# A change to a kernel

A Trainium2 kernel in raw Bass. Each change is traced through the code before it is run; then its result is given, and at the end why.

## The inputs

From the reference program:

~~~python
D_MODEL = 1024
BATCH = 1
SEQ = 1024
DEPTH = 2
GRID_W = 64
CTX_LEN = 256
EPS = 1e-6
ROPE_THETA = 10000.0
Q_BLOCK = 128
MIX_HALF = D_MODEL // 2
A_HEAD_DIM = 64
A_HEADS = MIX_HALF // A_HEAD_DIM
A_KV_HEADS = A_HEADS // 4
A_GROUP = A_HEADS // A_KV_HEADS
B_NOPE_DIM = 64
B_ROPE_DIM = 32
B_V_DIM = 64
B_HEADS = MIX_HALF // B_V_DIM
B_Q_RANK = D_MODEL // 4
B_KV_RANK = D_MODEL // 8
C_WIDTH = MIX_HALF
C_ORDER = 2
C_SHORT_K = 3
C_POS_EMB = 33
C_FILTER_HIDDEN = 64
C_DECAY_TARGET = 1e-2
C_DECAY_FRAC_SHORT = 0.3
C_DECAY_FRAC_LONG = 1.5
D_INNER = MIX_HALF
D_HEAD_DIM = 64
D_HEADS = D_INNER // D_HEAD_DIM
D_GROUPS = 2
D_STATE = 128
D_CONV_K = 3
D_CHUNK = 128
FF_HIDDEN = 4 * D_MODEL
A_SCALE = A_HEAD_DIM ** -0.5
B_SCALE = (B_NOPE_DIM + B_ROPE_DIM) ** -0.5
EVEN_KV_SIZES = (A_KV_HEADS * A_HEAD_DIM, A_KV_HEADS * A_HEAD_DIM, B_KV_RANK, B_ROPE_DIM)
EVEN_Q_SIZES = (A_HEADS * A_HEAD_DIM, B_Q_RANK)
EVEN_KV_COLS = sum(EVEN_KV_SIZES)
ODD_Z = D_INNER
~~~

The reference program's inputs, by name, type and shape:

~~~text
x: float32 [1, 1024, 1024]
c: float32 [1, 1024]
ctx: float32 [1, 256, 1024]
c_ctx: float32 [1024]
ada_w: float32 [2, 1024, 6144]
ada_b: float32 [2, 6144]
norm_g: float32 [2, 4, 1024]
ff_w1: float32 [2, 1024, 4096]
ff_w2: float32 [2, 4096, 1024]
at_w_in: float32 [1, 1024, 1184]
at_w_out: float32 [1, 1024, 1024]
ga_q_norm: float32 [1, 64]
ga_k_norm: float32 [1, 64]
ml_q_norm: float32 [1, 256]
ml_kv_norm: float32 [1, 128]
ml_w_q_up: float32 [1, 256, 768]
ml_w_kv_up: float32 [1, 128, 1024]
lc_w_in: float32 [1, 1024, 3088]
lc_w_out: float32 [1, 1024, 1024]
hy_short_w: float32 [1, 3, 1536]
hy_short_b: float32 [1, 1536]
hy_w1: float32 [1, 33, 64]
hy_b1: float32 [1, 64]
hy_w2: float32 [1, 64, 64]
hy_b2: float32 [1, 64]
hy_w3: float32 [1, 64, 2048]
hy_freq: float32 [1, 64]
hy_skip: float32 [1, 2, 512]
mb_conv_w: float32 [1, 3, 1024]
mb_conv_b: float32 [1, 1024]
mb_a_log: float32 [1, 2, 8]
mb_dt_bias: float32 [1, 2, 8]
mb_d_skip: float32 [1, 8]
mb_norm: float32 [1, 512]
~~~

## The kernel

This version passes the check below. Parts that the changes do not touch are left out, as marked.

~~~python
from contextlib import ExitStack, contextmanager
import math
import numpy as np
import concourse.bass as bass
from concourse import mybir
F32 = mybir.dt.float32
F32R = mybir.dt.float32r
ACT = mybir.ActivationFunctionType
ALU = mybir.AluOpType
AX = mybir.AxisListType
P = 128
D = 1024
KT = D // P
LAT, CTX = 1024, 256
TOK = LAT + CTX
CHUNKS = [(0, 512), (512, 512), (1024, 256)]
# ... lines 17 to 23 left out
B_NOPE, B_ROPE, B_V, B_HEADS = 64, 32, 64, 8
# ... lines 25 to 27 left out
KTILES = TOK // P
SQUARES_AT = 5
SHIFT_A, SCALE_A, GATE_A, SHIFT_M, SCALE_M, GATE_M = range(6)
VEC = {}
# ... lines 32 to 39 left out
def tile(nc, mem, name, shape, side="left", dtype=F32):
    return mem.enter_context(nc.sbuf_tensor(name, shape, dtype, side=side, allow_name_mangling=True))
def tile_r(nc, mem, name, shape, side="left"):
# ... lines 43 to 46 left out
    sems = [nc.alloc_semaphore(f"{n}_{len(STAGES)}") for n in names.split()]
# ... lines 48 to 51 left out
def vec(g, name, i=0, n=1):
    at = VEC[name][0] + i
# ... lines 54 to 61 left out
        self.sel_in, self.made, self.copied, self.turned, self.biased, self.folded = sems[3:]
# ... lines 63 to 65 left out
        self.src, self.sel_src = d["ada_w"], d["group_selector"]
# ... lines 67 to 80 left out
        s, bank = i % self.SLOTS, self.banks[i % len(self.banks)]
# ... lines 82 to 124 left out
def opening(nc, g, d):
    RING, NEEDED = 4, 4
    spans = CHUNKS
    C = len(spans)
# ... lines 129 to 262 left out
    def __init__(self, nc, mem, sems, product, after, shape=(KT, P)):
        self.raw_in, (self.rounded, self.split) = sems[:2], sems[2:]
        self.product, self.after = product, after
# ... lines 266 to 290 left out
def project_attention(nc, g, d, sc):
    TILES = 5
    units = [(t, a, n) for t in range(TILES) for a, n in CHUNKS]
    U = len(units)
    C = len(CHUNKS)
    names = "raw_in0 raw_in1 w_rounded w_split tabs_in product raw_out squared meaned logged rstd normed rotated halves roped stored0 stored1"
    names += " ada_in0 ada_in1 ada_in2 sel_in made copied turned biased folded"
    with stage(nc, names) as (mem, sems):
# ... lines 299 to 303 left out
        by_head, swap = tile(nc, mem, "ones_by_head", [P, P]), tile(nc, mem, "swap_halves", [P, P])
# ... lines 305 to 411 left out
    with stage(nc, names) as (mem, sems):
# ... lines 413 to 430 left out
        with nc.Block() as block:
# ... lines 432 to 534 left out
            def _(dve):
# ... lines 536 to 539 left out
                for v, (gi, a, n) in enumerate(gunits):
# ... lines 541 to 544 left out
                    for ti in range(size):
                        i = last_of[v] + 1 - size + ti
                        name, at = groups[gi][2]
# ... lines 548 to 558 left out
    units = [(h, c, a, n) for h in range(B_HEADS) for c, (a, n) in enumerate(CHUNKS)]
    U = len(units)
# ... lines 561 to 648 left out
def attention(nc, g, sc, out):
# ... lines 650 to 652 left out
    S, B = len(steps), TOK // QB
# ... lines 654 to 666 left out
    use = {}
# ... lines 668 to 675 left out
    for kind in range(2):
        rows = slice(0, (P, B_DK)[kind])
        items = (((0, 0), (0, 1), (1, 0)), ((0, 0), (0, 1), (1, 0), (1, 1)))[kind]
        I = len(items)
        COPIES = (2, 1)[kind]
        names = "raw_in0 raw_in1 v_in0 v_in1 rounded split scores maxed exped inverse probs filled emptied"
        with stage(nc, names) as (mem, sems):
# ... lines 683 to 700 left out
            with nc.Block() as block:
                @block.sync
                def _(sp):
                    for pair in range(PAIRS):
                        for n in range(I):
# ... lines 706 to 708 left out
                            for c in range(COPIES):
                                at = rows if kind == 1 else slice(64 * c, 64 * c + 64)
# ... lines 711 to 770 left out
                def _(dve):
                    def split_item(pair, n):
# ... lines 773 to 775 left out
                        if which == 1:
                            low, high, at = k_lo, k_hi, rows
                        else:
                            low, high, at = q_lo, q_hi, (slice(64, P) if kind == 0 else rows)
# ... lines 780 to 840 left out
def out_and_mlp(nc, g, src, w_out, w_ff, x_from, x_mid, x_to, layer, norm_to, tokens):
    EIGHTHS, PIECES, HT, BANKS, TURNS, RING = 8, 8, 4, 6, 4, 4
    SUM_OUT, SUM_X = 6, 7
    spans = chunks_of(tokens)
    C = len(spans)
# ... lines 846 to 848 left out
    units = [(i, half) for i, (c, e, j) in enumerate(steps) for half in range(1 if e is None or j < HT else 2)]
    unit_of = {x: u for u, x in enumerate(units)}
    through = [unit_of.get((i, 1), unit_of[i, 0]) + 1 for i in range(N)]
# ... lines 852 to 861 left out
    JOBS = 2 * C
# ... lines 863 to 870 left out
    for q in range(JOBS):
        pace_1, pace_2 = (3, 4) if q == 0 else (1, 1)
        if q < C:
            spread = KT * q + KT + (q > 0)
            gate = spread + 1 if q == 0 else max(free, at_step(0, 0, 2))
        else:
            end = at_step(chunk[q], EIGHTHS - 1, PIECES - 1)
            for k in range(KT):
                put(square_at, end - 3 + k // 2 + (k % 2) if q == JOBS - 1 else end + 1 + k, (q, k))
            spread = end + 1 if q == JOBS - 1 else end + 10
# ... lines 881 to 887 left out
        last = gate + (KT - 1) // pace_1
# ... lines 889 to 903 left out
    with stage(nc, names) as (mem, sems):
# ... lines 905 to 917 left out
        high, low, out = g.high, g.low, src
# ... lines 919 to 929 left out
        with nc.Block() as block:
            @block.sync
            def _(sp):
# ... lines 933 to 947 left out
                def store_x(q):
                    a, n = spans[chunk[q]]
                    dst = x_mid if q < C else x_to
                    for half in range(2):
                        k = slice(HT * half, HT * half + HT)
                        sp.wait_ge(x_added, KT * q + HT * half + HT)
                        sp.dma_start(dst[:, k, a:a + n], out[:, k, a:a + n]).then_inc(x_stored[half], 16)
# ... lines 955 to 965 left out
            def _(pe):
# ... lines 967 to 1014 left out
                for i in range(END):
# ... lines 1016 to 1023 left out
                    for q in spread_out_at.get(i, ()):
# ... lines 1025 to 1028 left out
                        pe.matmul(g.ps[:, SUM_OUT, 0:n], g.ones[:], acc_out[:, q % 2, 0:n], start=True, stop=True).then_inc(spread_out, 1)
                    for q in spread_x_at.get(i, ()):
# ... lines 1031 to 1034 left out
                        pe.matmul(g.ps[:, SUM_X, 0:n], g.ones[:], acc_x[:, 0:n], start=True, stop=True).then_inc(spread_x, 1)
            @block.scalar
            def _(act):
                def round_weights(i):
# ... lines 1039 to 1043 left out
                    act.activation(w_hi[:, i % 2], raw[:, i % 2], ACT.Copy).then_inc(w_rounded, 1)
                def round_source(c, k):
                    a, n = spans[c]
                    act.activation(high[:, k, a:a + n], src[:, k, a:a + n], ACT.Copy).then_inc(src_rounded, 1)
# ... lines 1048 to 1057 left out
                def root(q, made, rs, n, sums, logged, rstd):
                    act.wait_ge(made, q + 1)
                    act.activation(rs, g.ps[:, sums, 0:n], ACT.Ln, bias=g.eps[:], scale=1.0 / D).then_inc(logged, 1)
                    act.wait_ge(logged, q + 1)
                    act.activation(rs, rs, ACT.Exp, scale=-0.5).then_inc(rstd, 1)
# ... lines 1063 to 1068 left out
                for i in range(END):
# ... lines 1070 to 1103 left out
                    if i < N and e is None:
                        u = unit_of[i, 0]
                        act.wait_ge(product, u + 1)
                        act.activation(out[:, j, a:a + n], g.ps[:, u % BANKS, 0:n], ACT.Copy).then_inc(copied, 1)
# ... lines 1108 to 1117 left out
            def _(dve):
                def split_weights(i):
# ... lines 1120 to 1122 left out
                    dve.tensor_tensor(w_lo[:, i % 2], raw[:, i % 2], w_hi[:, i % 2], ALU.subtract).then_inc(w_split, 1)
                def split_source(c, k):
                    a, n = spans[c]
                    dve.wait_ge(src_rounded, KT * c + k + 1)
                    dve.tensor_tensor(low[:, k, a:a + n], src[:, k, a:a + n], high[:, k, a:a + n], ALU.subtract).then_inc(src_split, 1)
                def split_norm(q, k):
# ... lines 1129 to 1131 left out
                    dve.scalar_tensor_tensor(out=low[:, k, b:b + m], in0=turn[:, v % TURNS, 0:m], scalar=mod(norms[q], norms[q][2], q, k),
                                             in1=high[:, k, b:b + m], op0=ALU.add, op1=ALU.subtract).then_inc(split, 1)
# ... lines 1134 to 1158 left out
                for i in range(END):
# ... lines 1160 to 1171 left out
                    if i < N and e is not None and j < HT:
# ... lines 1173 to 1177 left out
                        dve.tensor_tensor(hid_lo[:, j, 0:n], square[:, v % 2, 0:n], hid_hi[:, j, 0:n], ALU.subtract).then_inc(hid_split, 1)
# ... lines 1179 to 1219 left out
def project_mamba(nc, g, d, high, low, xbc, gate, dt, adt):
    TILES, Z_TILES, BANKS = 8, 4, 4
    units = [(t, a, n) for t in range(TILES) for a, n in CHUNKS]
    zunits = [(t, a, n) for t in range(Z_TILES) for a, n in CHUNKS[:2]]
    U, C = len(units), len(CHUNKS)
    WIDE = LAT + CTX + 4
    LAT_AT, CTX_AT = 1, LAT + 3
    names = ("raw_in0 raw_in1 w_rounded w_split w_dt dt_rounded dt_split dt_rows dt_copied product dt_product raw_out z_out padded conv conv_read dt_out steps "
             "magnitude decayed logged a_exp tapped")
    with stage(nc, names) as (mem, sems):
        w_sems, (w_dt, dt_rounded, dt_split, dt_rows, dt_copied, product, dt_product, raw_out, z_out, padded, conv, conv_read, dt_out, steps,
               magnitude, decayed, logged, a_exp, tapped) = sems[:4], sems[4:]
        ring = WeightRing(nc, mem, w_sems, product, [C * (t + 1) for t in range(TILES)] + [U + 2 * (t + 1) for t in range(Z_TILES)])
# ... lines 1233 to 1239 left out
        over_tiles = lambda ap: ap.unsqueeze(1).to_broadcast(T16)
        with nc.Block() as block:
            def silu_conv(act, t):
                act.wait_ge(conv, t + 1)
                act.activation(xbc[:, t, 0:LAT], acc[:, t % 2, LAT_AT:LAT_AT + LAT], ACT.Silu, bias=vec(g, "conv_b", t)).then_inc(conv_read, 1)
                act.activation(xbc[:, t, LAT:TOK], acc[:, t % 2, CTX_AT:CTX_AT + CTX], ACT.Silu, bias=vec(g, "conv_b", t)).then_inc(conv_read, 1)
# ... lines 1246 to 1251 left out
            def _(pe):
# ... lines 1253 to 1258 left out
                for u, (t, a, n) in enumerate(units):
# ... lines 1260 to 1276 left out
            def _(act):
                act.preload_act_table_set("natural_log_exp_and_others")
                act.wait_ge(w_dt, 16)
                act.activation(wdt_high[:], wdt[:], ACT.Copy).then_inc(dt_rounded, 1)
                ring.round_piece(act, 0)
                for c, (a, n) in enumerate(CHUNKS):
                    act.wait_ge(dt_rows, c + 1)
                    act.activation(dt_row[:, a:a + n], g.ps[0:16, 4 + c, 0:n], ACT.Copy).then_inc(dt_copied, 1)
                act.wait_ge(padded, 1)
                for u, (t, a, n) in enumerate(units):
# ... lines 1287 to 1291 left out
                    at = LAT_AT + a if a < LAT else CTX_AT + a - LAT
                    act.activation(raw[:, t % 2, at:at + n], g.ps[:, u % BANKS, 0:n], ACT.Copy).then_inc(raw_out, 1)
                    if u % C == C - 1 and t >= 1:
                        silu_conv(act, t - 1)
                    if u == 2 * C - 1:
# ... lines 1297 to 1299 left out
                        act.activation(ex[:], mag[:], ACT.Exp, scale=-1.0).then_inc(decayed, 1)
                        act.activation(rate[:], vec(g, "a_log", 0, 16), ACT.Exp).then_inc(a_exp, 1)
# ... lines 1302 to 1305 left out
                for u, (t, a, n) in enumerate(zunits):
                    if u % 2 == 0:
                        ring.round_piece(act, TILES + t + 1)
                    act.wait_ge(product, U + u + 1)
                    act.activation(gate[:, t, a:a + n], g.ps[:, 4 + u % 2, 0:n], ACT.Silu).then_inc(z_out, 1)
            @block.vector
            def _(dve):
                dve.wait_ge(dt_rounded, 1)
                dve.tensor_tensor(wdt_low[:], wdt[:], wdt_high[:], ALU.subtract).then_inc(dt_split, 1)
                ring.split_piece(dve, 0)
                dve.memset(raw[:], 0.0).then_inc(padded, 1)
                for t in range(TILES):
# ... lines 1318 to 1322 left out
                    if t == 2:
                        dve.wait_ge(decayed, 1)
                        dve.tensor_scalar(one_e[:], ex[:], 1.0, None, ALU.add).then_inc(steps, 1)
                    if t == 3:
# ... lines 1327 to 1343 left out
                        dve.tensor_tensor(adt[:], dt[:], over_tiles(rate[:]), ALU.mult).then_inc(steps, 1)
# ... lines 1345 to 1349 left out
                    dve.tensor_scalar(out, raw[:, t % 2, 0:n], tap(0), None, ALU.mult).then_inc(tapped, 1)
                    dve.wait_ge(tapped, 2 * t + 1)
                    dve.scalar_tensor_tensor(out=out, in0=raw[:, t % 2, 1:1 + n], scalar=tap(1), in1=out, op0=ALU.mult, op1=ALU.add).then_inc(tapped, 1)
                    dve.wait_ge(tapped, 2 * t + 2)
                    dve.scalar_tensor_tensor(out=out, in0=raw[:, t % 2, 2:2 + n], scalar=tap(2), in1=out, op0=ALU.mult, op1=ALU.add).then_inc(conv, 1)
                for t in range(TILES, TILES + Z_TILES):
                    ring.split_piece(dve, t + 1)
def scan_states(nc, g, d, xbc, gate, dt, adt, out):
    CH, H, HD, G = P, 8, 64, 2
    LATC, NC = LAT // CH, TOK // CH
    fwd = list(range(LATC, NC)) + list(range(LATC))
    bwd = list(range(NC - 1, LATC - 1, -1)) + list(range(LATC - 1, -1, -1))
    units = [(dr, c) for pair in zip(fwd, bwd) for dr, c in enumerate(pair)]
    U = len(units)
    ys = [u for u, (dr, c) in enumerate(units) if c < LATC]
    Y = {u: i for i, u in enumerate(ys)}
    first_y = {}
    for u in ys:
        first_y.setdefault(units[u][1], u)
    xt = tile(nc, out.mem, "x_tokens", [P, NC, H * HD])
    bt = tile(nc, out.mem, "b_tokens", [P, NC, G * P])
    tri = tile(nc, out.mem, "triangles", [P, 2, P])
    with stage(nc, "tri_in turned read_out") as (mem, (tri_in, turned, read_out)):
        jobs = [(c, kind) for c in range(NC) for kind in range(2)]
        with nc.Block() as block:
            @block.sync
            def _(sp):
                sp.dma_start(tri[:], d["triangles"]).then_inc(tri_in, 16)
                sp.wait_ge(tri_in, 16)
            @block.tensor
            def _(pe):
                for i, (c, kind) in enumerate(jobs):
                    if i >= 4:
                        pe.wait_ge(read_out, i - 3)
                    for t in range(4 if kind == 0 else 2):
                        mm = pe.transpose(g.ps[:, i % 4, t * P:(t + 1) * P], xbc[:, 4 * kind + t, c * CH:(c + 1) * CH], g.ident[:])
                    mm.then_inc(turned, 1)
            @block.scalar
            def _(act):
                for i, (c, kind) in enumerate(jobs):
# ... lines 1390 to 1571 stand in the diff
        sq = tile(nc, mem, "norm_sq", [P, 2, LAT])
        rs = tile(nc, mem, "norm_rs", [P, LAT])
        total = g.ps[:, 0:2, :].rearrange("p b n -> p (b n)")
        with nc.Block() as block:
            @block.vector
            def _(dve):
                for t in range(T):
                    dve.scalar_tensor_tensor(out=y[:, t, :], in0=xbc[:, t, 0:LAT], scalar=vec(g, "d_skip", t), in1=y[:, t, :], op0=ALU.mult, op1=ALU.add).then_inc(skipped, 1)
                    dve.wait_ge(skipped, t + 1)
                    dve.tensor_tensor(y[:, t, :], y[:, t, :], gate[:, t, :], ALU.mult).then_inc(gated, 1)
                dve.wait_ge(rstd, 1)
                for t in range(T):
                    dve.scalar_tensor_tensor(out=out[:, t, 0:LAT], in0=y[:, t, :], scalar=vec(g, "mb_norm", t), in1=rs[:], op0=ALU.mult, op1=ALU.mult).then_inc(normed, 1)
            @block.scalar
            def _(act):
                act.preload_act_table_set("natural_log_exp_and_others")
                for t in range(T):
                    act.wait_ge(gated, t + 1)
                    if t >= 2:
                        act.wait_ge(square_used, t - 1)
                    act.activation(sq[:, t % 2, :], y[:, t, :], ACT.Square).then_inc(squared, 1)
                act.wait_ge(square_used, T)
                act.activation(rs[:], total, ACT.Ln, bias=g.eps[:], scale=1.0 / (T * P)).then_inc(logged, 1)
                act.wait_ge(logged, 1)
                act.activation(rs[:], rs[:], ACT.Exp, scale=-0.5).then_inc(rstd, 1)
            @block.tensor
            def _(pe):
                for t in range(T):
                    pe.wait_ge(squared, t + 1)
                    for a, n in CHUNKS[:2]:
                        mm = pe.matmul(total[:, a:a + n], g.ones[:], sq[:, t % 2, a:a + n], start=(t == 0), stop=(t == T - 1))
                    mm.then_inc(square_used, 1)
FOLD = LAT // 2
FT = FOLD // P
W_HY = 512
PI2_A, PI2_B = 6.28125, 0.0019350051879882812
PI2_C = 2 * math.pi - PI2_A - PI2_B
ROUND = 1.5 * 2 ** 23
BELOW_PI = 3.1415925
TILE_ORDER = (0, 2, 1, 3)
HALF = FOLD // 2
def even_or_odd(q, i):
    if q >= 2:
        return "odd", q - 2, slice(i * P, (i + 1) * P)
    return "even", 2 * q + i // 2, slice((i % 2) * P, (i % 2 + 1) * P)
def hyena_spectra(nc, g, d, spectra):
    ORD = 2
    HID = 64
    w3, both, dec, dec_sin, dec_row = spectra.w3, spectra.both, spectra.decay, spectra.decay_sin, spectra.decay_row
    alt_row, alt_col = spectra.alt_row, spectra.alt_col
    with stage(nc, "loaded tables_in product biased reduced sines flipped zeroed paired_w") as (mem, (loaded, tables_in, product, biased, reduced, sines, flipped, zeroed, paired_w)):
# ... lines 1623 to 1627 left out
        rows = slice(0, HID)
        with nc.Block() as block:
            @block.sync
            def _(sp):
# ... lines 1632 to 1634 left out
                tables = ((w3[0:HID, :], d["hy_w3"]), (dec[:], d["decay"]), (dec_sin[:], d["decay_sin"]), (dec_row[:], d["decay_middle"]),
                          (spectra.even[:], d["dft_even"]), (spectra.odd[:], d["dft_odd"]),
                          (alt_row[:], d["alt_row"]), (alt_col[:], d["alt_col"]))
                for dst, src in tables:
                    sp.dma_start(dst, src).then_inc(tables_in, 16)
                sp.wait_ge(tables_in, 16 * len(tables))
            @block.tensor
            def _(pe):
                pe.wait_ge(loaded, 48)
                for layer in range(2):
                    for c in range(2):
                        if layer:
                            pe.wait_ge(sines, 1)
                        w, src, kk = ((w1, zt, 33), (w2, h1, HID))[layer]
                        mm = pe.matmul(g.ps[rows, 2 * layer + c, :], w[0:kk, :], src[0:kk, c * BANK:(c + 1) * BANK], start=True, stop=True)
                    mm.then_inc(product, 1)
            @block.gpsimd
            def _(pool):
                pool.wait_ge(tables_in, 128)
                for o in range(ORD):
                    ahead, behind = w3[rows, (2 * o) * W_HY:(2 * o + 1) * W_HY], w3[rows, (2 * o + 1) * W_HY:(2 * o + 2) * W_HY]
                    pool.tensor_tensor(both[rows, o, 0, :], ahead, behind, ALU.add).then_inc(paired_w, 1)
                    pool.tensor_tensor(both[rows, o, 1, :], ahead, behind, ALU.subtract).then_inc(paired_w, 1)
# ... lines 1658 to 1694 left out
    with stage(nc, names) as (mem, sems):
# ... lines 1696 to 1705 left out
        rows = slice(0, 64)
        with nc.Block() as block:
            @block.sync
            def _(sp):
                for o in range(ORD):
                    for n in range(per_order):
# ... lines 1712 to 1717 left out
                        else:
                            sp.dma_start(spectra.last[o:o + 1], sp_out[0:1, e % 3, :]).then_inc(stored[e % 3], 16)
# ... lines 1720 to 1723 left out
            def _(pe):
# ... lines 1725 to 1737 left out
                def middle_products(o):
                    for n, at in enumerate((HALF, LAT - HALF)):
                        if 2 * o + n:
                            pe.wait_ge(row_weighed, 2 * o + n)
                        pe.matmul(g.ps[0:1, 4, :], h2[rows, at:at + 1], both[rows, o, 0, :], start=True, stop=True).then_inc(row_taps, 1)
# ... lines 1743 to 1781 left out
            def _(act):
                for e in range(ORD * per_order):
# ... lines 1784 to 1787 left out
                    if n < 4 * FT:
                        act.activation(sp_out[:, e % 3, :], g.ps[:, 5 + e % 3, :], ACT.Copy, scale=1.0 / LAT).then_inc(read_out, 1)
                        if n == 0:
                            act.wait_ge(read_out, e + 1)
                            act.activation(sp_out[0:1, e % 3, :], sp_out[0:1, e % 3, :], ACT.Copy, scale=0.5).then_inc(halved, 1)
                    else:
                        act.activation(sp_out[0:1, e % 3, :], g.ps[0:1, 5 + e % 3, :], ACT.Copy, scale=0.5 / LAT).then_inc(read_out, 1)
            @block.vector
            def _(dve):
                for o in range(ORD):
                    for n, t in enumerate(TILE_ORDER):
# ... lines 1799 to 1804 left out
                        for m in range(4):
                            weight = dec_sin[:, m % 2, :] if t == 0 and m >= 2 else dec[:, m % 2, t, :]
# ... lines 1807 to 1809 left out
                        dve.tensor_tensor(odd[:, 0, o, t, :], four[:, 0, :], four[:, 1, :], ALU.subtract).then_inc(paired, 1)
                        dve.tensor_tensor(odd[:, 1, o, t, :], four[:, 2, :], four[:, 3, :], ALU.add).then_inc(paired, 1)
                        dve.tensor_tensor(once[:, 1, t, :], four[:, 2, :], four[:, 3, :], ALU.subtract).then_inc(paired, 1)
                        if n == 1:
# ... lines 1814 to 1821 left out
                            dve.tensor_tensor(odd[0:1, 0, o, 2, :], mid[:, 0, :], mid[:, 1, :], ALU.subtract).then_inc(row_put, 1)
                        if n % 2 == 1:
                            j = n // 2
                            dve.wait_ge(paired, 4 * (q + 1))
                            for m, (x, op) in enumerate(((0, ALU.add), (0, ALU.subtract), (1, ALU.subtract), (1, ALU.add))):
                                dve.tensor_tensor(even[:, m, o, j, :], once[:, x, j, :], once[:, x, j + 2, :], op).then_inc(folded, 1)
def project_hyena(nc, g, d, high, low, u3):
    TILES, BANKS = 12, 8
    units = [(t, a, n) for t in range(TILES) for a, n in CHUNKS[:2]]
    C = 2
    with stage(nc, "raw_in0 raw_in1 w_rounded w_split product raw_out padded steps conv stored0 stored1") as (mem, sems):
# ... lines 1833 to 1836 left out
        with nc.Block() as block:
# ... lines 1838 to 1849 left out
            def _(pe):
                for u, (t, a, n) in enumerate(units):
# ... lines 1852 to 1857 left out
            def _(act):
                ring.round_piece(act, 0)
                act.wait_ge(padded, 1)
                for u, (t, a, n) in enumerate(units):
# ... lines 1862 to 1866 left out
                    act.activation(raw[:, t % 2, 1 + a:1 + a + n], g.ps[:, u % BANKS, 0:n], ACT.Copy).then_inc(raw_out, 1)
# ... lines 1868 to 1882 left out
def long_convs(nc, g, d, spectra, u3_src, u3):
    ORD, CT = 2, W_HY // P
    names = ("back_in u3_in0 u3_in1 u3_in2 h_in0 h_in1 h_in2 last_in cleared folded turned turned_out mid_turned mid_out even_folded product mult combined last_made "
             "presets inverse_even inverse_odd sym_out e_made f_made added times skipped gated")
    with stage(nc, names) as (mem, sems):
        (back_in, u3_in0, u3_in1, u3_in2, h_in0, h_in1, h_in2, last_in, cleared, folded, turned, turned_out, mid_turned, mid_out, even_folded, product, mult, combined, last_made,
# ... lines 1889 to 1914 left out
        with nc.Block() as block:
            @block.sync
            def _(sp):
                sp.dma_start(u3[:, 0:CT, :], u3_src[:, 0:CT, :]).then_inc(u3_in[0], 16)
                for o in range(ORD):
                    if o:
                        sp.wait_ge(last_made, 1)
                    sp.dma_start(hl[:], spectra.last[o:o + 1]).then_inc(last_in, 16)
# ... lines 1923 to 1934 left out
            def _(pe):
                n_turn = 0
                for o in range(ORD):
                    pe.wait_ge(folded, FOLDS * CT * (o + 1))
                    pe.wait_ge(cleared, o + 1)
# ... lines 1940 to 1943 left out
                    for s in range(2):
                        for jt in TILE_ORDER:
                            if n_turn >= 2:
                                pe.wait_ge(turned_out, n_turn - 1)
                            at = jt * P + jt // 2
                            for ct in range(CT):
                                mm = pe.transpose(g.ps[:, n_turn % 2, ct * P:(ct + 1) * P], fold[:, s, ct, at:at + P], g.ident[:])
# ... lines 1951 to 1979 left out
                    pe.wait_ge(last_made, o + 1)
                    for ct in range(CT):
                        v = o * CT + ct
                        cs = slice(ct * P, (ct + 1) * P)
# ... lines 1984 to 2004 left out
            def _(act):
                n_turn = 0
                for o in range(ORD):
                    act.wait_ge(mid_turned, o + 1)
                    act.activation(mid[:], g.ps[0:1, 2, :], ACT.Copy).then_inc(mid_out, 1)
                    for s in range(2):
                        for jt in TILE_ORDER:
                            act.wait_ge(turned, n_turn + 1)
                            act.activation(tim[:, s, jt, :], g.ps[:, n_turn % 2, :], ACT.Copy).then_inc(turned_out, 1)
                            n_turn += 1
                    act.wait_ge(even_folded, 8 * o + 2)
                    act.activation(tim[0:1, 0, 0, :], g.ps[0:1, 2, :], ACT.Copy).then_inc(mid_out, 1)
                    act.wait_ge(even_folded, 8 * o + 6)
                    act.activation(tim[0:1, 1, 2, :], g.ps[0:1, 7, :], ACT.Copy).then_inc(mid_out, 1)
                    act.activation(even[3][0][0:1, :], g.ps[0:1, 7, :], ACT.Copy).then_inc(mid_out, 1)
                    for ct in range(CT):
# ... lines 2021 to 2026 left out
                        act.activation(fb[:, v % 2, :], g.ps[:, f_bank, :], ACT.Copy).then_inc(sym_out, 1)
                        act.activation(eb[:, v % 2, :], g.ps[:, e_bank, :], ACT.Copy).then_inc(sym_out, 1)
            @block.gpsimd
            def _(pool):
                for v in range(ORD * CT):
# ... lines 2032 to 2036 left out
                    pool.tensor_tensor(s[:, FOLD:HALF:-1], e[:, 0:HALF], e[:, HALF:FOLD], ALU.subtract).then_inc(e_made, 1)
                    pool.tensor_copy(s[:, HALF:HALF + 1], f[:, 0:1]).then_inc(e_made, 1)
            @block.vector
            def _(dve):
                def clear(o):
                    dve.memset(fold[:, 1, :, HALF + 1:HALF + 2], 0.0).then_inc(cleared, 1)
                def fold_tile(src, ct):
                    x = src[:, ct, :]
                    for s, op in enumerate((ALU.add, ALU.subtract)):
                        dve.tensor_tensor(fold[:, s, ct, 1:HALF + 1], x[:, 1:HALF + 1], x[:, LAT - 1:LAT - HALF - 1:-1], op).then_inc(folded, 1)
                        dve.tensor_tensor(fold[:, s, ct, HALF + 2:WIDE], x[:, FOLD - 1:HALF:-1], x[:, FOLD + 1:LAT - HALF], op).then_inc(folded, 1)
                    dve.tensor_copy(fold[:, :, ct, 0:1], x[:, 0:1].unsqueeze(1).to_broadcast([P, 2, 1])).then_inc(folded, 1)
# ... lines 2049 to 2053 left out
                for o in range(ORD):
                    dve.wait_ge(mid_turned, o + 1)
                    for s in range(2):
                        dve.wait_ge(turned, 2 * FT * o + FT * (s + 1))
                        for j in range(2):
                            dve.wait_ge(turned_out, 2 * FT * o + FT * s + 2 * (j + 1))
                            for m in range(2):
                                op = (ALU.add, ALU.subtract) if s == 0 else (ALU.subtract, ALU.add)
# ... lines 2062 to 2125 left out
        g.ps = mem.enter_context(nc.psum_tensor("psum", [P, 8, BANK], F32))
        g.vec = sb("small_vectors", [P, NVEC])
        g.ident = sb("identity", [P, P])
        g.ones = sb("all_ones", [P, P])
# ... lines 2130 to 2144 left out
        sc.last = scratch("scratch_last", [2, W_HY])
# ... lines 2146 to 2161 left out
def layer_1(nc, g, d, sc):
    with ExitStack() as memory:
        project_hyena(nc, g, d, g.high, g.low, sc.u3)
        y = tile(nc, memory, "ssd_out", [P, 4, LAT], "right")
        xbc = tile(nc, memory, "xbc", [P, 8, TOK], "right")
        gate = tile(nc, memory, "gate", [P, 4, LAT], "right")
        dt, adt = tile(nc, memory, "dt", [P, KTILES, 16], "right"), tile(nc, memory, "adt", [P, KTILES, 16], "right")
# ... lines 2169 to 2177 left out
    spectra.h, spectra.last = sc.h, sc.last
# ... lines 2179 to 2219 left out
def rope_tables():
# ... lines 2221 to 2227 left out
    for tag, first, rot, heads in (("a", 0, A_DIM, 2), ("b", B_NOPE, B_ROPE, 1)):
        ang, half = angles(rot), rot // 2
        cos, sin, swap = np.ones((P, TOK), np.float32), np.zeros((P, TOK), np.float32), np.zeros((P, P), np.float32)
        for h in range(heads):
            at = first + h * rot
# ... lines 2233 to 2311 left out
    def put(name, cols, at=0):
# ... lines 2313 to 2347 left out
~~~

## The check

Each version is built for the chip and then run in the instruction-level simulator with its race detector on. The run must end, and the outputs must be finite and agree with the reference within bounds. A version can fail by a data race, a semaphore race, a deadlock, NaN or inf, wrong values, a read of memory that it has not written, or a refusal by the build. The simulator fills memory that was never written with NaN and refuses most reads of bytes that still belong to an earlier tile.

## Change 1, to the kernel above

~~~diff
--- before.py
+++ after.py
@@ -1390,182 +1390,188 @@
                     act.wait_ge(turned, i + 1)
                     dst = xt[:, c, :] if kind == 0 else bt[:, c, :]
                     act.activation(dst, g.ps[:, i % 4, 0:dst.shape[1]], ACT.Copy).then_inc(read_out, 1)
-    names = ("spread sums acs_out act_read last_made seg_made decay_done clamped seg_exp decay_dt weighted x_dt c_scaled gram "
-             "masked attended state_product kept state y_product y_out cleared")
+    names = ("strict_made small decayed decay_dt spread sums acs_read seg_exp weighted x_dt c_scaled gram masked attended "
+             "state_product kept state y_product y_out cleared")
     with stage(nc, names) as (mem, sems):
-        (spread, sums, acs_out, act_read, last_made, seg_made, decay_done, clamped, seg_exp, decay_dt, weighted, x_dt,
-         c_scaled, gram, masked, attended, state_product, kept, state, y_product, y_out, cleared) = sems
+        (strict_made, small, decayed, decay_dt, spread, sums, acs_read, seg_exp, weighted, x_dt, c_scaled, gram, masked, attended,
+         state_product, kept, state, y_product, y_out, cleared) = sems
         HL = [P, H, CH]
         HX = [P, H, HD]
+        strict = tile(nc, mem, "triangles_strict", [P, 2, P])
+        dec = tile(nc, mem, "decay_source", [P, 2, NC, H])
+        whole = tile(nc, mem, "decay_chunk", [P, NC, 2, H])
         au = tile(nc, mem, "adt_spread", [P, 2, H, CH])
-        acs = tile(nc, mem, "acs_source", [P, 2, H])
-        last = tile(nc, mem, "acs_left", [P, 2, H])
-        dec = tile(nc, mem, "decay_source", [P, 2, H])
-        whole = tile(nc, mem, "decay_chunk", [P, 2, H])
         xw = tile(nc, mem, "x_weighted", [P, 2, H, HD])
         xd = tile(nc, mem, "x_dt", [P, 2, H, HD])
         seg = tile(nc, mem, "segments", [P, 2, H, CH])
         ea = tile(nc, mem, "exp_acs", [P, 2, H, CH])
         gm = tile(nc, mem, "gram_masked", [P, 2, G, CH])
         st = tile(nc, mem, "states", [P, 2, 2, H, HD])
-        tmp = tile(nc, mem, "state_kept", [P, H, HD])
+        tmp = tile(nc, mem, "state_kept", [P, 2, H, HD])
         y = out.y
-        acs_ps = g.ps[:, 0:2, :].rearrange("p b (h l) -> p (b h) l", l=CH)
+        ACS, SEG, GRAM, STATE, Y_BANK = 0, 2, 4, 5, 6
+        acs_ps, seg_ps = (g.ps[:, x:x + 2, :].rearrange("p b (h l) -> p (b h) l", l=CH) for x in (ACS, SEG))
         by_head = lambda ap, shape: ap.unsqueeze(2).to_broadcast(shape)
-        ny = lambda u: sum(1 for v in ys if v < u)
+        NY = len(ys)
+        SMALL = NC * H
         with nc.Block() as block:
-            def y_read(dve, i):
-                c = units[ys[i]][1]
-                dve.wait_ge(y_product, i + 1)
-                src = g.ps[:, 5 + i % 2, :].rearrange("p (t l) -> p t l", l=CH)
-                dst = y[:, :, c * CH:(c + 1) * CH]
-                if first_y[c] == ys[i]:
-                    dve.tensor_copy(dst, src).then_inc(y_out, 1)
-                else:
-                    dve.wait_ge(y_out, Y[first_y[c]] + 1)
-                    dve.tensor_tensor(dst, dst, src, ALU.add).then_inc(y_out, 1)
             @block.tensor
             def _(pe):
-                def running_sums(u):
+                def small_sums():
+                    pe.wait_ge(strict_made, 1)
+                    for dr in range(2):
+                        pe.matmul(g.ps[:, STATE, dr * SMALL:(dr + 1) * SMALL].rearrange("p (c h) -> p c h", h=H), strict[:, dr, :], adt[:, :, 8 * dr:8 * dr + 8], start=True, stop=True)
+                    pe.matmul(g.ps[:, STATE, 2 * SMALL:4 * SMALL], g.ones[:], adt[:].rearrange("p c h -> p (c h)"), start=True, stop=True).then_inc(small, 1)
+                def running_sums(i):
+                    dr, c = units[ys[i]]
+                    pe.wait_ge(spread, H * (i + 1))
+                    if i >= 1:
+                        pe.wait_ge(acs_read, i)
+                    for b in range(2):
+                        mm = pe.matmul(g.ps[:, ACS + b, :], g.ones[:], au[:, i % 2, 4 * b:4 * b + 4, :].rearrange("p h l -> p (h l)"), start=True, stop=True)
+                    mm.then_inc(sums, 1)
+                    if i >= 1:
+                        pe.wait_ge(seg_exp, i)
+                    for b in range(2):
+                        mm = pe.matmul(g.ps[:, SEG + b, :], strict[:, dr, :], au[:, i % 2, 4 * b:4 * b + 4, :].rearrange("p h l -> p (h l)"), start=True, stop=True)
+                    mm.then_inc(sums, 1)
+                def state_products(u):
                     dr, c = units[u]
-                    pe.wait_ge(spread, u + 1)
-                    if u >= 1:
-                        pe.wait_ge(act_read, u)
-                        pe.wait_ge(last_made, u)
-                        if ny(u):
-                            pe.wait_ge(seg_made, ny(u))
-                    for b in range(2):
-                        pe.matmul(g.ps[:, b, :], g.ones[:], au[:, u % 2, 4 * b:4 * b + 4, :].rearrange("p h l -> p (h l)"), start=True, stop=True)
-                    pe.matmul(g.ps[:, 2, 0:H], tri[:, dr, :], adt[:, c, 8 * dr:8 * dr + 8], start=True, stop=True).then_inc(sums, 1)
-                running_sums(0)
-                for u, (dr, c) in enumerate(units):
-                    tok = slice(c * CH, (c + 1) * CH)
-                    if u in Y:
-                        i = Y[u]
-                        if i >= 1:
-                            pe.wait_ge(masked, i)
-                        for grp in range(G):
-                            mm = pe.matmul(g.ps[:, 4, grp * CH:(grp + 1) * CH], xbc[:, 4 + grp, tok], xbc[:, 6 + grp, tok], start=True, stop=True)
-                        mm.then_inc(gram, 1)
                     pe.wait_ge(weighted, u + 1)
                     if u >= 1:
                         pe.wait_ge(state, u)
                     for grp in range(G):
-                        mm = pe.matmul(g.ps[:, 3, grp * 256:(grp + 1) * 256], bt[:, c, grp * P:(grp + 1) * P],
+                        mm = pe.matmul(g.ps[:, STATE, grp * 256:(grp + 1) * 256], bt[:, c, grp * P:(grp + 1) * P],
                                        xw[:, u % 2, 4 * grp:4 * grp + 4, :].rearrange("p h x -> p (h x)"), start=True, stop=True)
                     mm.then_inc(state_product, 1)
-                    if u + 1 < U:
-                        running_sums(u + 1)
+                def gram_of(i):
+                    c = units[ys[i]][1]
+                    tok = slice(c * CH, (c + 1) * CH)
+                    if i >= 2:
+                        pe.wait_ge(masked, i - 1)
+                    for grp in range(G):
+                        at = (i % 2) * G * CH + grp * CH
+                        mm = pe.matmul(g.ps[:, GRAM, at:at + CH], xbc[:, 4 + grp, tok], xbc[:, 6 + grp, tok], start=True, stop=True)
+                    mm.then_inc(gram, 1)
+                def outputs(i):
+                    u = ys[i]
+                    dr = units[u][0]
+                    pe.wait_ge(attended, i + 1)
+                    pe.wait_ge(c_scaled, i + 1)
+                    pe.wait_ge(x_dt, i + 1)
+                    if i >= 2:
+                        pe.wait_ge(y_out, i - 1)
+                    for h in range(H):
+                        dst = g.ps[64 * (h % 2):64 * (h % 2) + 64, Y_BANK + i % 2, (h // 2) * CH:(h // 2 + 1) * CH]
+                        pe.matmul(dst, xd[:, i % 2, h, :], seg[:, i % 2, h, :], start=True, stop=False)
+                        mm = pe.matmul(dst, st[:, dr, (u // 2) % 2, h, :], ea[:, i % 2, h, :], start=False, stop=True)
+                    mm.then_inc(y_product, 1)
+                small_sums()
+                pe.wait_ge(decayed, 2)
+                gram_of(0)
+                running_sums(0)
+                for u in range(U):
+                    state_products(u)
                     if u in Y:
                         i = Y[u]
-                        pe.wait_ge(attended, i + 1)
-                        pe.wait_ge(c_scaled, i + 1)
-                        pe.wait_ge(x_dt, i + 1)
-                        if i >= 2:
-                            pe.wait_ge(y_out, i - 1)
-                        for h in range(H):
-                            dst = g.ps[64 * (h % 2):64 * (h % 2) + 64, 5 + i % 2, (h // 2) * CH:(h // 2 + 1) * CH]
-                            pe.matmul(dst, xd[:, i % 2, h, :], seg[:, i % 2, h, :], start=True, stop=False)
-                            mm = pe.matmul(dst, st[:, dr, (u // 2) % 2, h, :], ea[:, i % 2, h, :], start=False, stop=True)
-                        mm.then_inc(y_product, 1)
+                        if i + 1 < NY:
+                            gram_of(i + 1)
+                            running_sums(i + 1)
+                        outputs(i)
             @block.scalar
             def _(act):
-                for u, (dr, c) in enumerate(units):
-                    end = CH - 1 if dr == 0 else 0
-                    act.wait_ge(sums, u + 1)
-                    if u >= 2:
-                        act.wait_ge(last_made, u - 1)
-                        if ny(u - 1):
-                            act.wait_ge(seg_made, ny(u - 1))
-                        act.wait_ge(kept, u - 1)
-                    act.activation(acs[:, u % 2, :], g.ps[:, 2, 0:H], ACT.Copy).then_inc(acs_out, 1)
-                    done = act.activation(whole[:, u % 2, :], acs_ps[:, :, end], ACT.Exp)
-                    if u in Y:
-                        i = Y[u]
-                        if i >= 2:
-                            act.wait_ge(y_product, i - 1)
-                        done = act.activation(ea[:, i % 2], acs_ps, ACT.Exp)
-                    done.then_inc(act_read, 1)
-                    act.wait_ge(last_made, u + 1)
-                    if u >= 2:
-                        act.wait_ge(weighted, u - 1)
-                    act.activation(dec[:, u % 2, :], last[:, u % 2, :], ACT.Exp).then_inc(decay_done, 1)
-                    if u in Y:
-                        act.wait_ge(clamped, i + 1)
-                        act.activation(seg[:, i % 2], seg[:, i % 2], ACT.Exp).then_inc(seg_exp, 1)
+                def spread_adt(i):
+                    dr, c = units[ys[i]]
+                    if i >= 2:
+                        act.wait_ge(sums, 2 * (i - 1))
+                    for h in range(H):
+                        act.activation(au[:, i % 2, h, :], tri[:, dr, :], ACT.Copy, scale=adt[:, c, 8 * dr + h:8 * dr + h + 1]).then_inc(spread, 1)
+                def exponents(i):
+                    act.wait_ge(sums, 2 * i + 1)
+                    if i >= 2:
+                        act.wait_ge(y_product, i - 1)
+                    act.activation(ea[:, i % 2], acs_ps, ACT.Exp).then_inc(acs_read, 1)
+                    act.wait_ge(sums, 2 * i + 2)
+                    act.activation(seg[:, i % 2], seg_ps, ACT.Exp).then_inc(seg_exp, 1)
+                spread_adt(0)
+                act.wait_ge(small, 1)
+                act.activation(dec[:].rearrange("p d c h -> p (d c h)"), g.ps[:, STATE, 0:2 * SMALL], ACT.Exp).then_inc(decayed, 1)
+                act.activation(whole[:].rearrange("p c d h -> p (c d h)"), g.ps[:, STATE, 2 * SMALL:4 * SMALL], ACT.Exp).then_inc(decayed, 1)
+                spread_adt(1)
+                for i in range(NY):
+                    exponents(i)
+                    if i + 2 < NY:
+                        spread_adt(i + 2)
             @block.gpsimd
             def _(pool):
-                def spread_adt(u):
+                for i, u in enumerate(ys):
                     dr, c = units[u]
-                    if u >= 2:
-                        pool.wait_ge(sums, u - 1)
-                    pool.tensor_tensor(au[:, u % 2], tri[:, dr, :].unsqueeze(1).to_broadcast(HL),
-                                      by_head(adt[:, c, 8 * dr:8 * dr + 8], HL), ALU.mult).then_inc(spread, 1)
-                def x_by_dt(u):
-                    dr, c = units[u]
-                    i = Y[u]
                     if i >= 2:
                         pool.wait_ge(y_product, i - 1)
                     xh = xt[:, c, :].rearrange("p (h x) -> p h x", x=HD)
                     pool.tensor_tensor(xd[:, i % 2], xh, by_head(dt[:, c, 8 * dr:8 * dr + 8], HX), ALU.mult).then_inc(x_dt, 1)
-                spread_adt(0)
-                for u, (dr, c) in enumerate(units):
-                    if u + 1 < U:
-                        spread_adt(u + 1)
-                    if u in Y:
-                        x_by_dt(u)
             @block.vector
             def _(dve):
-                dve.memset(st[:], 0.0).then_inc(cleared, 1)
-                dve.wait_ge(cleared, 1)
-                for u, (dr, c) in enumerate(units):
-                    end = CH - 1 if dr == 0 else 0
-                    tok = slice(c * CH, (c + 1) * CH)
-                    dve.wait_ge(acs_out, u + 1)
-                    dve.wait_ge(act_read, u + 1)
-                    if u >= 2:
-                        dve.wait_ge(decay_done, u - 1)
-                    dve.tensor_tensor(last[:, u % 2, :], acs_ps[:, :, end], acs[:, u % 2, :], ALU.subtract).then_inc(last_made, 1)
-                    if u in Y:
-                        i = Y[u]
-                        if i >= 2:
-                            dve.wait_ge(y_product, i - 1)
-                        dve.tensor_tensor(seg[:, i % 2], acs_ps, by_head(acs[:, u % 2, :], HL), ALU.subtract).then_inc(seg_made, 1)
-                    dve.wait_ge(decay_done, u + 1)
-                    dve.tensor_tensor(dec[:, u % 2, :], dec[:, u % 2, :], dt[:, c, 8 * dr:8 * dr + 8], ALU.mult).then_inc(decay_dt, 1)
-                    dve.wait_ge(decay_dt, u + 1)
+                def weigh(u):
+                    dr, c = units[u]
                     if u >= 2:
                         dve.wait_ge(state_product, u - 1)
                     xh = xt[:, c, :].rearrange("p (h x) -> p h x", x=HD)
-                    dve.tensor_tensor(xw[:, u % 2], xh, by_head(dec[:, u % 2, :], HX), ALU.mult).then_inc(weighted, 1)
-                    if u in Y:
-                        dve.wait_ge(seg_made, i + 1)
-                        dve.tensor_scalar(seg[:, i % 2], seg[:, i % 2], 0.0, None, ALU.min).then_inc(clamped, 1)
-                    if u in Y:
-                        dve.wait_ge(act_read, u + 1)
-                        grouped = [P, G, H // G, CH]
-                        ea4 = ea[:, i % 2].rearrange("p (g e) l -> p g e l", g=G)
-                        dve.tensor_tensor(ea4, ea4, by_head(xbc[:, 6:8, tok], grouped), ALU.mult).then_inc(c_scaled, 1)
-                        dve.wait_ge(gram, i + 1)
-                        g2 = g.ps[:, 4, 0:G * CH].rearrange("p (g l) -> p g l", g=G)
-                        dve.tensor_tensor(gm[:, i % 2], g2, tri[:, dr, :].unsqueeze(1).to_broadcast([P, G, CH]), ALU.mult).then_inc(masked, 1)
-                        dve.wait_ge(masked, i + 1)
-                        dve.wait_ge(seg_exp, i + 1)
-                        s4 = seg[:, i % 2].rearrange("p (g e) l -> p g e l", g=G)
-                        dve.tensor_tensor(s4, s4, by_head(gm[:, i % 2], grouped), ALU.mult).then_inc(attended, 1)
-                    dve.wait_ge(act_read, u + 1)
+                    dve.tensor_tensor(xw[:, u % 2], xh, by_head(dec[:, dr, c, :], HX), ALU.mult).then_inc(weighted, 1)
+                def scale_and_mask(i):
+                    dr, c = units[ys[i]]
+                    tok = slice(c * CH, (c + 1) * CH)
+                    grouped = [P, G, H // G, CH]
+                    dve.wait_ge(acs_read, i + 1)
+                    ea4 = ea[:, i % 2].rearrange("p (g e) l -> p g e l", g=G)
+                    dve.tensor_tensor(ea4, ea4, by_head(xbc[:, 6:8, tok], grouped), ALU.mult).then_inc(c_scaled, 1)
+                    dve.wait_ge(gram, i + 1)
+                    g2 = g.ps[:, GRAM, (i % 2) * G * CH:(i % 2 + 1) * G * CH].rearrange("p (g l) -> p g l", g=G)
+                    dve.tensor_tensor(gm[:, i % 2], g2, tri[:, dr, :].unsqueeze(1).to_broadcast([P, G, CH]), ALU.mult).then_inc(masked, 1)
+                    dve.wait_ge(masked, i + 1)
+                    dve.wait_ge(seg_exp, i + 1)
+                    s4 = seg[:, i % 2].rearrange("p (g e) l -> p g e l", g=G)
+                    dve.tensor_tensor(s4, s4, by_head(gm[:, i % 2], grouped), ALU.mult).then_inc(attended, 1)
+                def update_state(u):
+                    dr, c = units[u]
                     if u >= 2:
                         dve.wait_ge(state, u - 1)
                     old, new = st[:, dr, (u // 2) % 2], st[:, dr, (u // 2 + 1) % 2]
-                    dve.tensor_tensor(tmp[:], old, by_head(whole[:, u % 2, :], HX), ALU.mult).then_inc(kept, 1)
+                    dve.tensor_tensor(tmp[:, u % 2], old, by_head(whole[:, c, dr, :], HX), ALU.mult).then_inc(kept, 1)
                     dve.wait_ge(kept, u + 1)
                     dve.wait_ge(state_product, u + 1)
                     if u - 2 in Y:
                         dve.wait_ge(y_product, Y[u - 2] + 1)
-                    dve.tensor_tensor(new, tmp[:], g.ps[:, 3, :].rearrange("p (h x) -> p h x", x=HD), ALU.add).then_inc(state, 1)
-                    if u in Y and i >= 1:
-                        y_read(dve, i - 1)
-                y_read(dve, len(ys) - 1)
+                    dve.tensor_tensor(new, tmp[:, u % 2], g.ps[:, STATE, :].rearrange("p (h x) -> p h x", x=HD), ALU.add).then_inc(state, 1)
+                def y_read(i):
+                    c = units[ys[i]][1]
+                    dve.wait_ge(y_product, i + 1)
+                    src = g.ps[:, Y_BANK + i % 2, :].rearrange("p (t l) -> p t l", l=CH)
+                    dst = y[:, :, c * CH:(c + 1) * CH]
+                    if first_y[c] == ys[i]:
+                        dve.tensor_copy(dst, src).then_inc(y_out, 1)
+                    else:
+                        dve.wait_ge(y_out, Y[first_y[c]] + 1)
+                        dve.tensor_tensor(dst, dst, src, ALU.add).then_inc(y_out, 1)
+                for dr in range(2):
+                    made = dve.tensor_tensor(strict[:, dr, :], g.ones[:], tri[:, dr, :], ALU.subtract)
+                made.then_inc(strict_made, 1)
+                dve.memset(st[:], 0.0).then_inc(cleared, 1)
+                dve.wait_ge(cleared, 1)
+                dve.wait_ge(decayed, 2)
+                for dr in range(2):
+                    dve.tensor_tensor(dec[:, dr], dec[:, dr], dt[:, :, 8 * dr:8 * dr + 8], ALU.mult).then_inc(decay_dt, 1)
+                dve.wait_ge(decay_dt, 2)
+                weigh(0)
+                for u in range(U):
+                    if u in Y:
+                        scale_and_mask(Y[u])
+                    if u + 1 < U:
+                        weigh(u + 1)
+                    update_state(u)
+                    if u in Y and Y[u] >= 1:
+                        y_read(Y[u] - 1)
+                y_read(NY - 1)
 def gate_norm(nc, g, xbc, gate, y, out):
     T = 4
     with stage(nc, "skipped gated squared square_used logged rstd normed") as (mem, (skipped, gated, squared, square_used, logged, rstd, normed)):
~~~

### Trace

1. Hunks in order.
   - Names: `acs_out act_read last_made seg_made decay_done clamped` go; `strict_made small decayed acs_read` come. The unpacking order matches the name string.
   - Tiles: `strict`, `dec` [P,2,NC,H] and `whole` [P,NC,2,H] are new or enlarged; `acs` and `last` go; `tmp` gets two slots.
   - PSUM: ACS is banks 0-1, SEG 2-3, GRAM 4, STATE 5, Y 6-7.
   - PE: `small_sums`, two-part `running_sums(i)`, `state_products`, `gram_of` with two halves of one bank, `outputs`, new order.
   - ACT: `spread_adt` (from Pool), two Exp over whole tables, `exponents`.
   - Pool: only `x_dt`.
   - DVE: `strict`, `dec` times `dt`, `weigh` one unit ahead, `scale_and_mask`, `update_state`, `y_read`.

2. Sizes. LATC=8, NC=10, U=20. The first four units are chunks 8 and 9, so `ys` = 4..19, NY=16, Y[u]=u-4. SMALL=80. `small_sums` fills columns 0:80, 80:160 and 160:320 of bank 5, inside 512. Moving operands are [P,10,8] and 160 columns; shapes agree. `dec` flattens as d,c,h, like columns dr*80+8c+h; `whole` flattens as c,d,h, like `adt`'s 16c+8dr+h. Layouts match.

3. Do the values agree? `strict` = 1 - `tri`, so strict^T·adt is total minus running sum, the old `last`. ones^T·adt is the total, the old value at `end`. SEG is sum over k of strict[k,s]·tri[k,l]·adt[k,h]: forward this covers s<k<=l, equal to acs[l]-acs[s]; for l<s it is an empty sum, 0, so exp gives 1, which `gm` then masks. Backward it covers l<=k<s, the same with the direction turned. The removed clamp only affected the masked side, given the decay sign the old clamp presumed. Values hold.

4. Who writes the new bytes first? `strict` needs `tri`, loaded in the earlier stage, and g.ones. The increment sits only on the second subtract; the Trainium skill's PSUM page calls the VectorE queue strict FIFO, and the increment is attached to an engine instruction. PE waits `strict_made` 1. `dec` and `whole` are written after `small` 1, and DVE reads after `decayed` 2 and `decay_dt` 2. All have writers.

5. Is the ACT spread legal? `act.activation(au..., tri..., ACT.Copy, scale=adt[..., one column])` has a [P,1] pointer scale, which ACTIVATE takes. It increments eight times per i; PE waits H*(i+1): 8, 16, ..., 128. Slot reuse: i=2 waits `sums` 2, the SEG matmuls of i=0; i=15 waits `sums` 28, those of i=13. The counts fit.

6. ACS and SEG banks. PE i=1 waits `acs_read` 1 before banks 0-1 and `seg_exp` 1 before banks 2-3; at i=15 both are 15. ACT is their only reader and waits `sums` 2i+1 then 2i+2. `ea` and `seg` slots wait y_product i-1: for i=2, 1, which is outputs(0). Closed.

7. STATE bank. state_products(0) follows `decayed` 2, so the Exp reads of bank 5 are over. state_products(u) waits `state` u: the DVE add of u-1 has finished reading. `weigh(u+1)` waits state_product u, freeing `xw` slot (u+1)%2. `tmp[u%2]` is reused after `state` u-1. outputs(i) reads `st` slot (u//2)%2, written by u-2, covered by the same PE wait; that slot is rewritten at u+2 after `y_product` Y[u]+1. Closed.

8. Deadlock? Start: DVE strict, PE small, ACT decayed, DVE weigh(0), PE state_products(0). At u=4 PE needs weighted 5 and state 4, both from DVE trip 3; ACT exponents(0) needs sums 1 and 2, issued before the loop. DVE trip 4 needs acs_read 1, gram 1, seg_exp 1, then state_product 5. PE running_sums(1) needs spread 16 and seg_exp 1, neither depending on DVE trip 4. outputs(0) needs attended 1. Last trip u=19: outputs(15) needs y_out 14, given by y_read(13) in trip 18. No cycle appears.

9. Y banks: outputs(i) into bank 6+i%2 waits y_out i-1, the read of i-2. Heads write different columns or halves, each group closed before the next opens. y_read(i-1) uses the other bank. Closed.

10. GRAM. `at = (i % 2) * G * CH + grp * CH` gives columns 0:256 for even i and 256:512 for odd. Fp32 at 512 columns is exactly one 2 KiB bank, so both halves are bank 4. PE waits `if i >= 2: pe.wait_ge(masked, i - 1)`. DVE reads all 128 partitions with `g2 = g.ps[:, GRAM, ...]` after `gram` i+1. Does anything keep gram_of(i+1) away from the mask of i?
   - u=4: PE passes weighted 5 and state 4 from DVE trip 3, then issues gram_of(1) with no wait, writing 256:512. DVE in trip 4 passes `gram` 1, already met before the loop, and reads 0:256. No wait places either before the other: `masked` 1 is not awaited by PE here, and DVE does not await `gram` 2.
   - u=5: gram_of(2) waits masked 1, while DVE reads for i=1.
   - u=18: gram_of(15) waits masked 14, while the mask of i=14 raises masked to 15.
   
   Could another wait order them? state_products(4) needs only trip 3. running_sums(1) comes after the gram. The first PE wait reaching past mask 0 is `attended` 1 in outputs(0), after gram_of(1). DVE's next wait on later PE work is `y_product`, after the mask. Nothing orders them.

11. Does disjoint bytes excuse this? By the Trainium skill's PSUM page, a TensorE write and a VectorE access to one bank and quadrant collide even at disjoint columns, raising `PSUM_COLLISION`; protection must be by bank. The previous version waited `masked` i before gram i, which did separate them.

12. Pool: `x_dt` waits y_product i-1 for slot reuse; it touches no PSUM. SBUF growth is about 4 KiB, and the total cannot be formed from the printed lines.

13. Weighing: values, slots and progress hold. The unordered pair in bank 4, from u=4 through u=18, is a PSUM bank conflict and is the first fault expected. Actual overlap depends on timing, though the missing order does not. The forecast is a race report.

Verdict before the run: it fails with a data race (chance of passing: 10 in 100).

### Result

The version failed with a data race.

~~~text
PsumBankConflict: PSUM bank conflict (core 0): PE WRITE(psum) and the earlier DVE READ(psum) both use PSUM bank 4, partitions 0-31, and nothing orders them: the earlier instruction is DVE instruction #1652 and engine PE is only synchronized with DVE instructions through #1650.
Prior Instruction I-23429 : DVE TensorTensor wait:S[gram_11]>=1 out=[dt.float32@gram_masked_22569_set:[[512, 128], [1, 256]]] in=[dt.float32@psum_set+2048:[[4096, 128], [1, 256]], dt.float32@triangles_22409_set:[[256, 128], [0, 2], [1, 128]]] op=AluOpType.mult  update:S[masked_11]++1
Current Instruction I-22606 :  PE Matmult out=[dt.float32@psum_set+2304:[[4096, 128], [1, 128]]] in=[dt.float32@xbc_21191_set+8576:[[10240, 128], [1, 128]], dt.float32@xbc_21191_set+6016:[[10240, 128], [1, 128]]] start_tensor_calc=True stop_tensor_calc=True tile_size=(128, 128) tile_position=(0, 0) 
~~~

## Trying a fix

Step 10 found it: PE's write at psum+2304 is `gram_of(1)`, and DVE #1652, waiting `gram` 1 and reading from psum+2048, is the mask of i=0. PE is synchronized only through #1650. A repair must make `gram_of(i)` await `masked` i, from i=1.

~~~diff
--- before.py
+++ after.py
@@ -1448,6 +1448,6 @@
                     c = units[ys[i]][1]
                     tok = slice(c * CH, (c + 1) * CH)
-                    if i >= 2:
-                        pe.wait_ge(masked, i - 1)
+                    if i >= 1:
+                        pe.wait_ge(masked, i)
                     for grp in range(G):
                         at = (i % 2) * G * CH + grp * CH
~~~

Every gram write now follows the mask read of i-1, and that mask already waits for its own gram, so bank 4 alternates. The new risk is a cycle: `masked` i+1 needs `acs_read` i+1 and `gram` i+1, whose PE work was issued a trip earlier, and DVE's previous trip needs nothing later. No cycle follows. A fault hidden behind the first report, in the values or another bank, remains possible but none is visible. Chance of passing: 92 in 100.

The patched version passed the check.

The run confirms the cure, though not on a chip: mask and next gram now alternate on bank 4. It gives up overlapping that pair, and the two halves no longer buy anything. "A repair must make `gram_of(i)` await `masked` i" is too strong: placing `gram_of(i + 1)` after `outputs(i)`, whose `attended` wait implies the mask, would also order it. No further place to mend shows.

## Why change 1 failed

Order is owed per bank and quadrant, not per byte, as the message and the Trainium skill's PSUM page have it. Before the change `pe.wait_ge(masked, i)` for i >= 1 kept it. By that page a TensorE write against a VectorE access raises `PSUM_COLLISION` even at disjoint columns, and colliding reads mostly return wrong data, so a chip is harmed whenever the two overlap in time; not run.

The trace in hindsight. The forecast was right, and steps 10 and 11 decided it: the first found the missing order, the second the bank rule that defeats the disjoint-columns excuse. Recounting finds NY=16, `sums` 28, y_out 14 and the roughly 4 KiB of growth (exactly 4096 bytes per partition) correct.

One sentence of step 10 is false: that DVE's next wait on later PE work is `y_product`. In trip 5 DVE waits for `gram` 2, which is `gram_of(1)` itself, and then for `state_product` 6, issued after it, both ahead of its first `y_product` wait. All of them come after the mask of i=0, so the finding stands.

The checker objects to the missing order itself, as step 13 forecast; whether the two accesses overlap on a chip still depends on timing. The patched version keeps the algebra of step 3, the table layouts and the SEG, STATE and Y protections, and it passed.

To carry over. When a change splits one 2 KiB PSUM bank into column halves and relaxes a reuse wait, check that accesses of two different engines to the same bank and quadrant are still ordered, reads included, since disjoint columns do not separate them.
